# A change to a kernel

A Trainium2 kernel in raw Bass. Each change is traced through the code before it is run; then its result is given, and at the end why.

## The inputs

From the reference program:

~~~python
D_MODEL = 1024
BATCH = 1
SEQ = 256
DEPTH = 1
CHUNK = 64
Q_BLOCK = 128
HEAD_DIM = 64
D_MIX = D_MODEL
SB_HEADS = 8
SB_WIDTH = SB_HEADS * HEAD_DIM
RW_WIDTH = D_MIX - SB_WIDTH
RW_HEADS = RW_WIDTH // HEAD_DIM
DECAY_LORA = 64
AAA_LORA = 64
GATE_LORA = 128
RW_PROJ = 3 * RW_WIDTH + DECAY_LORA + AAA_LORA + GATE_LORA
PROJ_WIDTH = 3 * SB_WIDTH + RW_PROJ
D_FF = 2816
FFN_HALF = 0.5
RMS_EPS = 1e-6
LNX_EPS = 64e-5
GRID_W = 64
CTX_LEN = 256
EPS = 1e-6
N_HEADS = 8
HEAD_DIM_2 = D_MODEL // 16
QK_W = N_HEADS * 2 * HEAD_DIM_2
V_W = N_HEADS * 2 * HEAD_DIM_2
ATTN_SCALE = HEAD_DIM_2 ** -0.5
ROT_FREQS = HEAD_DIM_2 // 4
ROPE_BASE = 10000.0
LAMBDA_STD = 0.1
F_GROUPS = 4
F_GROUP_DIM = D_MODEL // 8
F_W = F_GROUPS * F_GROUP_DIM
Q_OFF = 0
K_OFF = Q_OFF + QK_W
V_OFF = K_OFF + QK_W
F_OFF = V_OFF + V_W
GA_OFF = F_OFF + F_W
GF_OFF = GA_OFF + D_MODEL
PROJ_W = GF_OFF + D_MODEL
N_GROUPS = 4
EXPERTS_PER_GROUP = 4
N_EXPERTS = N_GROUPS * EXPERTS_PER_GROUP
def setup_inputs(seed=0):
    out = dict(first_inputs(seed))
    for name, value in second_inputs(seed + 1).items():
        if name != "x":
            out[name + "_2"] = value
    return out
def setup_inputs(seed=0):
    import zlib
    import numpy as np
    out = dict(_drawn_inputs(seed))
    spreads = {}
    factors = {'sb_q_norm': 3.624,
     'sb_k_norm': 3.914,
     'rw_w2': 5.597,
     'rw_a0': 3.681,
     'rw_k_k': 4.615,
     'rw_k_a': 3.308,
     'rw_ln_w': 3.91,
     'rw_ln_b': 8.0,
     'norm_ffn2': 3.319,
     'b_mod_2': 3.524,
     'norm1_g_2': 8.0,
     'norm2_g_2': 6.545,
     'lam_q1_2': 64.0,
     'lam_k1_2': 64.0,
     'lam_q2_2': 5.192,
     'lam_k2_2': 4.702,
     'subln_g_2': 8.0,
     'b_router_group_2': 8.0,
     'b_router_expert_2': 8.0,
     'final_g_2': 8.106}
    for name, (base, spread) in spreads.items():
        noise = np.random.default_rng([zlib.crc32(name.encode()), seed]).standard_normal(out[name].shape)
        drawn = base * np.exp(spread * noise) if base else spread * noise
        out[name] = __import__('jax').numpy.asarray(drawn.astype(out[name].dtype))
    for name, factor in factors.items():
        out[name] = (out[name] * factor).astype(out[name].dtype)
    return out
~~~

## The kernel

This version passes the check below. Parts that the changes do not touch are left out, as marked.

~~~python
from contextlib import ExitStack
import numpy as np
import concourse.bass as bass
from concourse import mybir
P = 128
F32 = mybir.dt.float32
F32R = mybir.dt.float32r
U32 = mybir.dt.uint32
ACT = mybir.ActivationFunctionType
ALU = mybir.AluOpType
AX_X = mybir.AxisListType.X
T = 256
TT = T // P
D = 1024
KT = D // P
# ... lines 16 to 28 left out
RING = 6
HI_RING = 3
CONSTS = {}
def _columns(name, n, _at=[0]):
    CONSTS[name] = (_at[0], n)
    _at[0] += n
    return _at[0]
for _n, _w in (("ident", 128), ("eps", 2), ("ones", 128), ("dft_d", 256), ("dft_n", 1024), ("iota", 64), ("rev", 16), ("fold", 32), ("half", 2), ("neg_half", 2),
               ("causal", 384), ("head_mean", 128), ("neg_tri", 128), ("neg_ones", 128), ("causal_add", 384),
               ("levels", 6 * 64), ("strict", 64), ("incl", 64), ("cos", 256), ("sin", 256), ("eye_st", 64)):
    N_CONST = _columns(_n, _w)
# ... lines 40 to 56 left out
    put("eps", np.tile([EPS, LNX_EPS], (P, 1)))
# ... lines 58 to 116 left out
def build(nc, a, out):
    ctx = ExitStack()
    with ctx:
        shared = {
# ... lines 121 to 141 left out
            "dve_once": [("first_lo", 2), ("mu_rest", 1), ("q_gain", 1), ("ctx_lo", 1), ("n4_lo", 1),
# ... lines 143 to 148 left out
        for what, count, tags in (("ss", 2, ("n1", "n2", "n3", "ctx", "n4", "n5", "n6")),
                                  ("root", 2, ("n1", "n2", "n3", "ctx", "n4", "n5", "n6")),
                                  ("scaled", 2, ("n1", "n2", "n3", "ctx", "n4", "n5")),
                                  ("turned", 4, ("n1", "n2", "n3", "ctx", "n4", "n5")),
                                  ("cols_a", 4, ("ctx", "n4", "n5")),
                                  ("cols_v", 4, ("ctx", "n4", "n5")),
# ... lines 155 to 163 stand in the diff
            for name, n in events:
                base[name] = (group, count)
                count += n
        def S(name):
            group = base.get(name, (name, 0))[0]
            if group not in sems:
                sems[group] = ctx.enter_context(nc.semaphore(group))
            return sems[group]
        def W(name, n):
            before = base.get(name, (name, 0))[1]
            return S(name), n + before if before else n
        def sb(name, shape):
            return ctx.enter_context(nc.sbuf_tensor(name, shape, F32))
# ... lines 177 to 181 left out
        cst, cst_r = with_r("cst", [P, N_CONST])
# ... lines 183 to 190 left out
        ps = ctx.enter_context(nc.psum_tensor("ps", [P, 8, 512], F32))
# ... lines 192 to 194 left out
        def V(name, i=0):
            at, _ = VEC_AT[name]
            return vec[:, at + i:at + i + 1]
# ... lines 198 to 203 left out
        ident, ones, head_mean = C("ident"), C("ones"), C("head_mean")
# ... lines 205 to 239 left out
        def win_hi(j):
            block = (23, 21, 17, 25, None, 23, 25, None, 4, 25, 7, None, 5)[j]
            whole = gb_r[:, :, :].rearrange("p g n -> p (g n)") if block is None else AR(block, SLOT)
            return whole.rearrange("p (k n) -> p k n", k=KT)
        def hi_cols(n):
            return hi(n).rearrange("p (k n) -> p k n", k=KT)
        def lo_cols(n):
            return lo(n).rearrange("p (k n) -> p k n", k=KT)
        def hi_rows(n):
            return hi(n).rearrange("p (k n) -> p k n", k=2)
        def lo_rows(n):
            return lo(n).rearrange("p (k n) -> p k n", k=2)
        def at(static, it, per):
            return static if it is None else it * per + static
        def last_first(last, fs):
            if last:
# ... lines 256 to 261 stand in the diff
        N_WMOD = N_WIN + 13
        N_WOUT = N_WMOD + 24
        N_FFN2 = N_WOUT + 4
        N_WIN2 = N_FFN2 + 3 * FFC
        N_GATES = N_WIN2 + 14
        N_FO = N_WIN2 + 22
# ... lines 268 to 287 left out
        h_lo, h_hi = hall_r[:, 0], hall_r[:, 1]
        xn = A(25, 2048).rearrange("p (t n) -> p t n", t=TT)
# ... lines 290 to 368 left out
        pick_t = cst_r[:, past + 1588:past + 1844].rearrange("p (t n) -> p t n", t=TT)
        pos_tab, gate_tab = A(4, 144), A(4, 136, 144)
        n_rounds = A(4, 1, 280)
        rt = lambda j, n=32: A(8, n, 32 * j)
        first_eps = small[:, 71:72]
        EPS_COL, LNX_COL = C("eps")[:, 0:1], C("eps")[:, 1:2]
# ... lines 375 to 380 stand in the diff
        w_dn = a["w_exp_down_2"].rearrange("e (c p k) n -> e c p k n", c=2, p=P)
        w_cols = {k: a[k].rearrange("(k p) n -> p k n", p=P) for k in
                  ("ffn1_gate", "ffn1_up", "w_in", "ffn2_gate", "ffn2_up", "w_mod_2", "w_in_2", "w_attn_out_2")}
        w_rows = {k: a[k].rearrange("(k p) n -> p k n", p=P) for k in
                  ("ffn1_down", "w_out", "ffn2_down", "w_out_2")}
        @block.sync
        def _(sp):
            def load(n, src, it=None, per=0):
                if n >= RING:
                    sp.wait_ge(*W("w_used", at(n - RING + 1, it, per)))
                view = slot(n).rearrange("p (k n) -> p k n", k=src.shape[1])
                sp.dma_start(view, src).then_inc(S(f"w_in_slot{n % RING}"), 16)
# ... lines 393 to 396 left out
            def ffn(n0, tag):
                def chunk(i, it=None):
                    if n0 + n_gate(i) == N_FFN1 and it is None:
                        sp.dma_start(cols(N_FFN1)[:, KT // 2:KT, :], w_cols["ffn1_gate"][:, KT // 2:KT, 0:256]).then_inc(
                            S(f"w_in_slot{N_FFN1 % RING}"), 16)
                    else:
                        load(n0 + n_gate(i), c256(tag + "_gate", at(i, it, 2)), it, 6)
                    load(n0 + n_up(i), c256(tag + "_up", at(i, it, 2)), it, 6)
                    if i >= 1:
# ... lines 406 to 411 stand in the diff
                for i in range(FFN_PEEL + 2 * FFN_LOOP, FFC):
                    chunk(i)
                load(n0 + n_down(FFC - 1), r256(tag + "_down", FFC - 1))
            for t in range(TT):
                sp.dma_start(x[:, t, :], a["x"][t * P:(t + 1) * P, :]).then_inc(S(f"x_in{t}"), 16)
            sp.dma_start(cols(N_FFN1)[:, 0:KT // 2, :], w_cols["ffn1_gate"][:, 0:KT // 2, 0:256]).then_inc(
                S("first_in"), 16)
            ffn(N_FFN1, "ffn1")
            for j, c in enumerate([6 + c for c in RW_ORDER] + list(range(6))):
# ... lines 421 to 426 stand in the diff
            ffn(N_FFN2, "ffn2")
            W2_ORDER = (4, 5, 6, 7, 0, 1, 2, 3) + tuple(range(8, 22))
            for j, c in enumerate(W2_ORDER):
                load(N_WIN2 + j, c256("w_in_2", c))
            for c in range(2):
                load(N_FO + c, w_four[:, :, c * 512:(c + 1) * 512])
            for c in range(4):
                load(N_AO + c, c256("w_attn_out_2", c))
            sp.wait_ge(*W("w_used", N_FO))
            for at_, n, name in ((0, 4, "w_router_group_2"), (4, 16, "w_router_expert_2")):
                for c in range(2):
                    sp.dma_start(w_route[:, 4 * c:4 * c + 4, at_:at_ + n],
                                 a[name].rearrange("(c p k) n -> c p k n", c=2, p=P)[c]).then_inc(S("route_in"), 16)
            sp.dma_start(row_f, a["rows"][:, 0:1044]).then_inc(S("route_in"), 16)
            def load_expert(m, four, u=0):
                w, c = (w_gu[m // 4], m % 4 // 2) if m < 8 else (w_dn, m % 4 // 2)
                src = w.rearrange("(q i) c p k n -> q i c p k n", i=4)[bass.ds(four, 1), 2 * u + m % 2, c, :, :, :].squeeze(0)
                sp.dma_start(exp_slot(m, u).rearrange("p (k n) -> p k n", k=src.shape[1]), src).then_inc(
                    exp_loaded(m, u)[0], 16)
            def next_ones(pair, u, four):
                for m in range(TWICE, PAIR):
                    sp.wait_ge(*W("w_used", nth(N_EXP + m + 1, pair, u, PAIR)))
                    load_expert(m, four, 1 - u)
            def second_ones(pair, u, four):
                for m in range(TWICE):
                    sp.wait_ge(*W("w_used", nth(N_EXP + m + 1, pair, u, PAIR)))
                    load_expert(m, four, u)
            sp.wait_ge(*W("att_a", 16))
# ... lines 455 to 457 left out
            sp.wait_ge(*W("w_used", N_FO + 2))
            load_expert(7, 0)
            sp.wait_ge(*W("y_four", 2))
# ... lines 461 to 463 left out
            for m in range(RING):
                sp.wait_ge(*W("w_used", N_EXP + m - RING + 1))
                load_expert(m, 0)
                if m == 1:
                    sp.wait_ge(*W("y_mix", 4))
# ... lines 469 to 471 left out
            sp.wait_ge(*W("w_used", N_AO + 4))
            load_expert(0, 0, 1)
            sp.wait_ge(*W("x4_done", 4))
            load_expert(1, 0, 1)
            sp.wait_ge(*W("logits_t", 2))
            load_expert(2, 0, 1)
            sp.wait_ge(*W("gathered", 1))
            sp.wait_ge(*W("n5_scaled", 2))
            load_expert(3, 0, 1)
            sp.dma_start(gb[:, 0, :], a["rows"][:, 0:D].broadcast_to([P, D])).then_inc(S("final_gain"), 16)
# ... lines 482 to 490 left out
            sp.wait_ge(*W("rounds", 1))
# ... lines 492 to 499 left out
            for t in range(TT):
                sp.wait_ge(*W("final", t + 1))
                sp.dma_start(out[t * P:(t + 1) * P, :], xn[:, t, :]).then_inc(S("stored"), 16)
            sp.wait_ge(*W("stored", 16 * 2))
        @block.gpsimd
        def _(pool):
# ... lines 506 to 513 left out
            pool.wait_ge(*W("w_used", N_FFN1 + 3 * FFC))
# ... lines 515 to 542 left out
        def _(pe):
            def weight(n, it=None, per=0):
                pe.wait_ge(*W(f"w_in_slot{n % RING}", at(16 * (n // RING + 1), it, 16 * per // RING)))
            def split_weight(n, it=None, per=0):
                pe.wait_ge(*W("w_lo", at(n_split(n) + 1, it, per)))
            def mm(out_, lhsT, rhs, start=True, stop=True, group=False):
                return pe.matmul(out_, lhsT, rhs, start=start, stop=stop, skip_group_check=group)
            def norm_transposes(tag, b0=0, src=None):
                for t in range(TT):
                    pe.wait_ge(*W(tag + "_scaled", t + 1))
                    for k in range(KT):
                        if t == 1 and k == KT // 2 and tag in norm_after:
                            pe.wait_ge(*W(tag + "_scaled", 3))
                        m = pe.transpose(ps[:, b0 + k // 2, (k % 2) * T + t * P:(k % 2) * T + (t + 1) * P],
# ... lines 557 to 562 stand in the diff
            def mm3(out_, w, h, start=True, stop=True, group=False):
                for i, j in ((0, 0), (1, 0), (0, 1)):
                    m = pe.matmul(out_, w[i], h[j], start=start and i + j == 0, stop=stop and j == 1,
                                  skip_group_check=group)
                return m
# ... lines 568 to 594 stand in the diff
                    m.then_inc(S("w_used"), 1)
                def down(i, it=None):
                    n = n0 + n_down(i)
                    split_weight(n, it, 6)
                    pe.wait_ge(*W(tag + "_hidden", at(i + 1, it, 2)))
                    if i == 0 and tag == "f2":
                        normed("ctx")
                    for f, t, hs_ in last_first(i == FFC - 1, range(2)):
                        for h in hs_:
                            m = mm3(ps[:, 4 + 2 * t + h, :],
                                    [z[:, i % 2, f, t * P:(t + 1) * P] for z in (hid_hi, hid_lo)],
                                    [w[:, f, h * 512:(h + 1) * 512] for w in (hi_rows(n), lo_rows(n))],
                                    start=i == 0 and f == 0, stop=i == FFC - 1 and f == 1, group=True)
                        if i == FFC - 1 and (f, t + h) == (1, 1):
                            m.then_inc(S("row_part"), 1)
                    m.then_inc(S("w_used"), 1)
# ... lines 611 to 629 left out
            def out_rows(n0, c, fs=range(2)):
# ... lines 631 to 639 left out
                if f == 1:
                    m.then_inc(S("w_used"), 1)
            def mod_part(i):
                vec_, part = divmod(i, 4)
# ... lines 644 to 656 left out
                m.then_inc(S("w_used"), 1)
            def mod_turned():
                pe.wait_ge(*W("mod_kept", 3))
                pe.wait_ge(*W("y_centred", 2))
                for q, vec_ in enumerate(MOD_VECTORS[:2]):
                    for h in range(2):
                        pe.transpose(ps[:, 0, q * 256 + h * P:q * 256 + (h + 1) * P],
                                     mod_rows[:, 256 * vec_ + h * P:256 * vec_ + (h + 1) * P], ident)
                for q, vec_ in enumerate(MOD_VECTORS[2:]):
                    by_four = mod_rows[:, 256 * vec_:256 * (vec_ + 1)].rearrange("p (n k) -> p k n", k=4)
                    for k in range(4):
                        for h in range(2):
                            m = mm(ps[h * HD:(h + 1) * HD, 1, 16 * q + 4 * k:16 * q + 4 * k + 4], by_four[:, k, :],
                                   ident.rearrange("p (j r) -> p j r", j=4)[:, :, 0])
                m.then_inc(S("mod_turned"), 1)
            pe.wait_ge(*W("c_zero", 2))
            zeros = c_pad[:, :, :].rearrange("p k n -> p (k n)")
# ... lines 674 to 686 stand in the diff
                if j >= 4:
                    pe.wait_ge(*W("win_copied", j - 3))
# ... lines 689 to 698 stand in the diff
                                    start=k == 0, stop=k == KT - 1)
                        else:
                            m = mm3(ps[:, j % 4, f * T:(f + 1) * T], [z[:, k, f * P:(f + 1) * P] for z in w],
                                    [h_hi[:, k, :], h_lo[:, k, :]], start=k == 0, stop=k == KT - 1)
                m.then_inc(S("w_used"), 1)
            lora_w, lora_a, lora_g = small_w["w2"], small_w["a2"], small_w["g2"]
# ... lines 705 to 808 left out
            def inv(level, t, what):
# ... lines 810 to 813 left out
                for h in range(8):
                    i = 8 * t + h
                    w, r, bank = {"x": (level_a[level % 2], inv_t, t if level else 7), "t": (inv_tt, inv_x, 4),
# ... lines 817 to 824 left out
                m.then_inc(S("inv_" + what), 1)
# ... lines 826 to 906 left out
            out_rows(N_WOUT, 0, (0,))
            pe.wait_ge(*W("y_sq", 2))
            four(2, lambda o, k: mm(o, head_mean, sq[:, k, :]), "y_var")
            out_rows(N_WOUT, 0, (1,))
            out_rows(N_WOUT, 1)
            mod_turned()
# ... lines 913 to 921 stand in the diff
                split_weight(n)
                if j >= 4:
                    pe.wait_ge(*W("ctx_copied", 3))
                    pe.wait_ge(*W("w2_copied", j - 1))
                b0 = 6 if j == 3 else 2 * (j % 2)
                if group == "v":
                    for t in range(4):
                        for k in range(KT):
                            m = mm3(ps[:, b0 + t // 2, (t % 2) * 256:(t % 2 + 1) * 256],
                                    [z[:, t // 2, k, (t % 2) * P:(t % 2 + 1) * P] for z in (both_hi, both_lo)],
                                    [hi_cols(n)[:, k, :], lo_cols(n)[:, k, :]], start=k == 0, stop=k == KT - 1)
# ... lines 933 to 943 left out
                m.then_inc(S("w_used"), 1)
# ... lines 945 to 973 left out
            def gate(h, f):
# ... lines 975 to 982 left out
                if f:
                    m.then_inc(S("w_used"), 1)
# ... lines 985 to 1048 left out
            for c in range(2):
# ... lines 1050 to 1056 left out
                m.then_inc(S("w_used"), 1)
            for c in range(4):
# ... lines 1059 to 1067 left out
                m.then_inc(S("w_used"), 1)
            for c in range(4):
# ... lines 1070 to 1083 left out
                m.then_inc(S("w_used"), 1)
# ... lines 1085 to 1117 left out
            def scatter(n, h, sem=None):
                for t in range(TT):
                    for j, y in enumerate((y_hi, y_lo)):
                        if t == 0:
                            pe.wait_ge(*W(("y_hi", "y_lo")[j], n(h + 1, 2)))
                        m = mm(ps[:, 4 + 2 * t + h, :], pick_t[:, t, :], y[:, h, :], start=False, stop=False,
                               group=True)
# ... lines 1125 to 1148 left out
            def turn(pair, u):
                n = lambda a, per=1: nth(a, pair, u, per)
                for w in range(2):
                    for c in range(2):
# ... lines 1153 to 1158 left out
                        for k in range(4):
                            for e in range(2):
# ... lines 1161 to 1163 left out
                                if k == 3:
                                    m.then_inc(S("w_used"), 1)
# ... lines 1166 to 1196 left out
                for c in range(2):
# ... lines 1198 to 1200 left out
                    for f in range(2):
                        for h in range(2):
                            for e in range(2):
# ... lines 1204 to 1207 left out
                                if f == 1 and h == 1:
                                    m.then_inc(S("w_used"), 1)
# ... lines 1210 to 1218 left out
        def _(act):
            def f(out_, in_, func, **kw):
                return act.activation(out_, in_, func, **kw)
            def fetch(func):
                f(small[:, 70:71], EPS_COL, func)
            def norm(tag):
                for t in range(TT):
                    first = tag == "n1"
                    act.wait_ge(*(W(f"x_in{t}", 16) if first else W(norm_after[tag], 2 + t)))
                    if t and not first:
                        half, rest = x[:, t, 0:512], x[:, t, 512:1024]
                        f(xn[:, t, 0:512], half, ACT.Square, accum_out=halves_ss[:, 0:1]).then_inc(S(tag + "_ss"), 1)
                        act.wait_ge(*W(tag + "_ss", 2))
                        f(half_mean[:, 0:1], halves_ss[:, 0:1], ACT.Identity, scale=1.0 / D, bias=EPS_COL).then_inc(
                            S(tag + "_ss"), 1)
                        act.wait_ge(*W(norm_after[tag], 4))
                        f(xn[:, t, 512:1024], rest, ACT.Square, accum_out=halves_ss[:, 1:2]).then_inc(
                            S(tag + "_ss"), 1)
                        act.wait_ge(*W(tag + "_ss", 4))
                        f(rstd[:, t:t + 1], halves_ss[:, 1:2], ACT.Sqrt, scale=1.0 / D,
                          bias=half_mean[:, 0:1]).then_inc(S(tag + "_root"), 1)
                    else:
                        f(xn[:, t, :], x[:, t, :], ACT.Square, accum_out=ssum[:, t:t + 1]).then_inc(
                            S(tag + "_ss"), 1)
                        act.wait_ge(*W(tag + "_ss", t + 1))
                        f(rstd[:, t:t + 1], ssum[:, t:t + 1], ACT.Sqrt, scale=1.0 / D,
                          bias=first_eps if first else EPS_COL).then_inc(S(tag + "_root"), 1)
            def norm_cols(tag, gain, shift=None, b0=0, c=1):
                for k in range(4, 8):
                    act.wait_ge(*W(tag + "_turned", k // 2 + 1))
                    f(hall[:, c, k, :], ps[:, b0 + k // 2, (k % 2) * T:(k % 2 + 1) * T], ACT.Identity,
# ... lines 1250 to 1258 stand in the diff
                    if n < N_GATES + 2:
                        act.wait_ge(*W("roped", 8))
                    else:
                        act.wait_ge(*W("w_used", n - 1))
# ... lines 1263 to 1269 stand in the diff
            f(small[:, 70:71], first_eps, ACT.Sqrt)
            norm("n1")
            for g in range(2):
                act.wait_ge(*(W(f"w_in_slot{N_FFN1 % RING}", 16) if g else W("first_in", 16)))
                f(hi_cols(N_FFN1)[:, 4 * g:4 * g + 4, :], cols(N_FFN1)[:, 4 * g:4 * g + 4, :], ACT.Copy).then_inc(
# ... lines 1275 to 1281 stand in the diff
            f(vec[:, c0:c0 + 16], vec[:, c0:c0 + 16], ACT.Silu).then_inc(S("c_silu"), 1)
            def ffn(n0, tag):
                def chunk(i, it=None):
                    act.wait_ge(*W("w_used", at(n0 + n_gate(i) + 1, it, 6)))
                    if i >= 2:
                        act.wait_ge(*W(tag + "_hidden", at(i - 1, it, 2)))
                    f(sg[:, i % 2, :], ps[:, 2 * (i % 2), :], ACT.Silu).then_inc(S(tag + "_silu"), 1)
                    for n in ffn_chunks(i):
                        split(n0 + n + HI_RING, it, 6)
# ... lines 1291 to 1299 left out
            ffn(N_FFN1, "f1")
            def high_in(j):
                n = N_WIN + j
                act.wait_ge(*W(f"w_in_slot{n % RING}", 16 * (n // RING + 1)))
                f(win_hi(j), cols(n), ACT.Copy).then_inc(S("win_hi"), 1)
            high_in(0)
# ... lines 1306 to 1315 stand in the diff
            def copy_out(j):
                act.wait_ge(*W("w_used", N_WIN + j + 1))
                bank = ps[:, j % 4, :].rearrange("p (f n) -> p f n", f=2)
                if j < 7:
                    if j == 0:
                        act.wait_ge(*W("mu_rest", 1))
                    for g in range(2):
                        tile = 2 * RW_ORDER[j] + g
                        m = f(mixed(j, g), bank[:, g, :], ACT.Copy, scale=mu_rest[:, tile:tile + 1])
# ... lines 1325 to 1330 left out
                f(o, bank, ACT.Copy).then_inc(S("win_copied"), 1)
# ... lines 1332 to 1337 left out
            for k in range(4):
                act.wait_ge(*W("lora_w", k // 2 + 1))
                f(sig_w[:, k, :], ps[:, 4 + k // 2, (k % 2) * T:(k % 2 + 1) * T], ACT.Sigmoid,
                  bias=V("rw_w0", k)).then_inc(S("sig_w"), 1)
            for k in range(4):
                act.wait_ge(*W("lora_a", k // 2 + 1))
                f(av[:, k, :], ps[:, 6 + k // 2, (k % 2) * T:(k % 2 + 1) * T], ACT.Sigmoid,
                  bias=V("rw_a0", k)).then_inc(S("sig_a"), 1)
            copy_out(2)
            act.wait_ge(*W("cum", 1))
            f(w_in_, cum, ACT.Exp, scale=-DECAY).then_inc(S("decays"), 1)
            f(w_inv, cum, ACT.Exp, scale=DECAY).then_inc(S("decays"), 1)
            act.wait_ge(*W("cum", 2))
            f(w_ex, sig_w, ACT.Exp, scale=-DECAY).then_inc(S("decays"), 1)
            act.wait_ge(*W("decays", 1))
            f(w_end, w_in_.rearrange("p k (c n) -> p k c n", n=CH)[:, :, :, CH - 1], ACT.Copy).then_inc(
# ... lines 1354 to 1358 left out
            for h in range(2):
                act.wait_ge(*W("lora_g", h + 1))
                f(g_rw[:, 2 * h:2 * h + 2, :], ps[:, 4 + h, :].rearrange("p (f n) -> p f n", f=2),
                  ACT.Copy).then_inc(S("g_copied"), 1)
# ... lines 1363 to 1366 left out
            f(sq, banks(6), ACT.Sqrt, scale=float(HD)).then_inc(S("kk_norm"), 1)
# ... lines 1368 to 1386 left out
            for t in range(TT):
                act.wait_ge(*W("b_turned", t + 1))
                f(b_tok[:, t, :], ps[:, 4 + t, :], ACT.Copy).then_inc(S("b_tok"), 1)
# ... lines 1390 to 1394 left out
            for t in range(TT):
                act.wait_ge(*W("k_turned", t + 1))
                f(k_tok[:, t, :], ps[:, 6 + t, :], ACT.Copy).then_inc(S("k_tok"), 1)
# ... lines 1398 to 1402 left out
            def sb_exp(j, part):
                f(part, part, ACT.Exp, scale=-1.0).then_inc(S("sb_exp"), 1)
            def sb_log(j, part):
                act.wait_ge(*W("sb_exp", j + 1))
                f(part, part, ACT.Ln, bias=1.0).then_inc(S("sb_ln"), 1)
            def sb_weights(g):
                for j, part in enumerate((sb_a[:, g], sb_b[:, :, 2 * g:2 * g + 2, :])):
                    act.wait_ge(*W("sb_expo", 2 * g + j + 1))
                    f(part, part, ACT.Exp).then_inc(S("sb_att"), 1)
            def keep_mod(b):
                act.wait_ge(*W("w_used", N_WMOD + 8 * (b + 1)))
                f(mod_rows[:, 512 * b:512 * (b + 1)], ps[:, 6 + b % 2, :], ACT.Copy).then_inc(S("mod_kept"), 1)
# ... lines 1415 to 1434 left out
            for level in range(1, 6):
# ... lines 1436 to 1438 left out
                for t in range(TT):
# ... lines 1440 to 1444 left out
                    f(inv_x[:, 8 * t:8 * t + 8, :], ps[:, t, :].rearrange("p (i n) -> p i n", n=CH),
                      ACT.Copy).then_inc(S("x_kept"), 1)
            keep_mod(1)
            for c in range(NCH):
# ... lines 1449 to 1451 left out
                f(rhs_z[rows_, c % 2, :], ps[rows_, 0, :], ACT.Copy).then_inc(S("rhs_kept"), 1)
                act.wait_ge(*W("rec_y", c + 1))
                f(y_rw[:, :, c * CH:(c + 1) * CH], ps[:, 2 + c % 2, 0:256].rearrange("p (k n) -> p k n", k=4),
                  ACT.Copy).then_inc(S("y_kept"), 1)
# ... lines 1456 to 1481 left out
            def ctx_columns():
                act.wait_ge(*W("mod_cols", 3))
                act.wait_ge(*W("ctx_turned", 4))
                for k in range(4, 8):
                    f(ctx_h[:, k, :], ps[:, 4 + k // 2, (k % 2) * T:(k % 2 + 1) * T], ACT.Identity,
                      scale=mod(5, k), bias=mod(4, k)).then_inc(S("ctx_cols_a"), 1)
                act.wait_ge(*W("ctx_cols_v", 4))
                act.wait_ge(*W("ctx_cols_a", 4))
                f(both_hi[:, 0], ctx_h, ACT.Copy).then_inc(S("ctx_high"), 1)
            def ctx_keys(j):
                act.wait_ge(*W("ctx_part", j + 1))
                f(k_all[:, 2 * j:2 * j + 2, 0:T], ps[:, j, :].rearrange("p (f n) -> p f n", f=2), ACT.Copy).then_inc(
# ... lines 1494 to 1507 left out
            def keep_product(j):
# ... lines 1509 to 1513 left out
                if j < 8:
                    if j >= 2:
                        act.wait_ge(*W("roped", j - 1))
                    f(rope_raw[j % 2], halves(3 + j) if j < 3 else ps[:, 6:8, T:2 * T] if j == 3 else halves(b0),
                      ACT.Copy).then_inc(S("w2_copied"), 1)
                elif j < 12:
                    f(v_all[:, :, (j - 8) * 256:(j - 7) * 256], banks(b0), ACT.Copy).then_inc(S("w2_copied"), 1)
                else:
                    o = f_t if j < 14 else ga if j < 18 else gf
                    first = 2 * ((j - 12) % 2 if j < 14 else (j - 14) % 4)
                    f(o[:, first:first + 2, :], halves(b0), ACT.Copy).then_inc(S("w2_copied"), 1)
# ... lines 1525 to 1537 left out
            def keep_head(h):
                act.wait_ge(*W("att_o", h + 1))
                f(heads[:, :, h, :], ps[:, 1, 0:T].rearrange("p (t n) -> p t n", t=TT), ACT.Copy).then_inc(
# ... lines 1541 to 1550 left out
            for h in range(8):
# ... lines 1552 to 1559 left out
                for t in range(TT):
# ... lines 1561 to 1563 left out
                    f(att_t[h % 2][:, :, t * P:(t + 1) * P], ps[:, 2 + t, :].rearrange("p (k n) -> p k n", k=4),
                      ACT.Copy).then_inc(S("att_t"), 1)
# ... lines 1566 to 1572 left out
            f(heads_rms, heads_ss, ACT.Sqrt, scale=1.0 / P, bias=EPS_COL).then_inc(S("heads_root"), 1)
            act.wait_ge(*W("att_turned", 16))
            for t in (1, 0):
                for g in range(2):
                    act.wait_ge(*W("dft_1", 2 * (1 - t) + g + 1))
                    f(dft_mid[:, t, 2 * g:2 * g + 2, :], halves(2 * t + g), ACT.Copy).then_inc(S("dft_mid"), 1)
            def heads_high(j):
                act.wait_ge(*W("heads_turned", j + 1))
                f(heads_hi[:, 2 * j:2 * j + 2, :], halves(4 + j), ACT.Copy, scale=small[:, 44:45]).then_inc(
# ... lines 1582 to 1588 left out
            for g in range(2):
# ... lines 1590 to 1592 left out
                f(four_t[:, 2 * g:2 * g + 2, :], halves(g), ACT.Copy).then_inc(S("four_t"), 1)
                act.wait_ge(*W("four_t", g + 1))
                f(four_hi[:, 2 * g:2 * g + 2, :], four_t[:, 2 * g:2 * g + 2, :], ACT.Copy).then_inc(S("four_hi"), 1)
# ... lines 1596 to 1602 left out
            for c in range(4):
# ... lines 1604 to 1606 left out
                f(y_mix_hi[:, s2, :], y_mix[:, s2, :], ACT.Copy).then_inc(S("y_mix_hi"), 1)
            act.wait_ge(*W("w_used", N_AO))
            for o in (y_hi, y_lo):
                f(o, cst[:, 0:1024].rearrange("p (h n) -> p h n", h=2), ACT.Copy, scale=0.0).then_inc(S("y_zero"), 1)
            f(pick_t, cst[:, 0:256].rearrange("p (t n) -> p t n", t=TT), ACT.Copy, scale=0.0).then_inc(S("y_zero"), 1)
# ... lines 1612 to 1616 left out
            f(logit_bias, ps[:, 7, 0:20], ACT.Copy).then_inc(S("route_c0"), 1)
            for t in range(TT):
                act.wait_ge(*W("x4_done", 2 * t + 2))
                f(xn[:, t, :], x[:, t, :], ACT.Square, accum_out=ssum[:, t:t + 1]).then_inc(S("n5_ss"), 1)
                act.wait_ge(*W("n5_ss", t + 1))
                f(rstd[:, t:t + 1], ssum[:, t:t + 1], ACT.Sqrt, scale=1.0 / D, bias=EPS_COL).then_inc(
                    S("n5_root"), 1)
                if t == 0:
                    for c in range(2):
                        act.wait_ge(*W("n5_turned", c + 1))
                        f(x4_t[:, 4 * c:4 * c + 4, 0:P], ps[:, 4 + c, :].rearrange("p (k n) -> p k n", k=4),
                          ACT.Copy).then_inc(S("n5_cols_a"), 1)
            act.wait_ge(*W("logits_t", 1))
            f(logits_t[:, 0:P], ps[:, 0, 0:P], ACT.Copy).then_inc(S("logits_kept_a"), 1)
            for t in range(TT):
                act.wait_ge(*W("n5_inv", t + 1))
                f(xn[:, t, :].rearrange("q (c k p) -> q c k p", c=2, k=4),
                  x[:, t, :].rearrange("q (c p k) -> q c k p", c=2, k=4), ACT.Copy,
                  scale=rstd[:, t:t + 1]).then_inc(S("n5_scaled"), 1)
# ... lines 1636 to 1642 left out
            def select(ks):
                for k in ks:
                    f(h_sel[:, k], ps[:, 3, (k % 2) * T:(k % 2 + 1) * T].rearrange("p (u n) -> p u n", u=2),
                      ACT.Identity, scale=mod(3, k), bias=mod(2, k)).then_inc(S("h_sel_a"), 1)
# ... lines 1647 to 1650 left out
            f(xn_hi, xn, ACT.Copy).then_inc(S("xn_hi"), 1)
            def turn(pair, u):
                n = lambda a, per=1: nth(a, pair, u, per)
                act.wait_ge(*W("w_used", n(N_EXP + 4, 12)))
# ... lines 1655 to 1659 left out
                f(hs_t, ps[:, 0, :].rearrange("p (k n) -> p k n", k=4), ACT.Copy).then_inc(S("hs_t"), 1)
# ... lines 1661 to 1663 left out
                for h in range(2):
                    act.wait_ge(*W("y_full", n(h + 3, 2)))
                    f(y_hi[:, h, :], y_e[:, h, :], ACT.Copy).then_inc(S("y_hi"), 1)
# ... lines 1667 to 1670 left out
            for h in range(2):
                for t in range(TT):
# ... lines 1673 to 1680 left out
                    else:
                        act.wait_ge(*W("n6_mean", t + 1))
                        f(rstd[:, t:t + 1], halves_ss[:, 2 + t:3 + t], ACT.Sqrt, scale=1.0 / D,
                          bias=half_mean[:, t:t + 1]).then_inc(S("n6_root"), 1)
        @block.vector
        def _(v):
            steps = [0]
            def link(ins):
                steps[0] += 1
                ins.then_inc(S("v_step"), 1)
                v.wait_ge(*W("v_step", steps[0]))
            stt, ts, tt = v.scalar_tensor_tensor, v.tensor_scalar, v.tensor_tensor
            def norm_rows(tag):
# ... lines 1694 to 1700 stand in the diff
                v.wait_ge(*W("w_hi", at(n_split(n) + 1, it, per)))
# ... lines 1702 to 1710 stand in the diff
                    src = ps[:, b0 + k // 2, (k % 2) * T:(k % 2 + 1) * T]
                    o = hall[:, c, k, :]
                    if shift:
                        m = ts(o, src, gain(k), shift(k), ALU.mult, ALU.add)
                    else:
                        m = ts(o, src, gain(k), None, ALU.mult)
                    m.then_inc(S(tag + "_cols_v"), 1)
            def add_rows(tag, used, scale):
                parts_of = {"x1_done": 0, "x2_done": 2, "x3_done": 4}
                for t, h in ((0, 0), (0, 1), (1, 0), (1, 1)):
                    v.wait_ge(*(W("row_part", parts_of[tag] + t + 1) if t + h < 2 else W("w_used", used)))
                    s = slice(h * 512, (h + 1) * 512)
                    stt(x[:, t, s], ps[:, 4 + 2 * t + h, :], scale, x[:, t, s], ALU.mult, ALU.add).then_inc(S(tag), 1)
            def ffn(n0, tag):
                def chunk(i, it=None):
# ... lines 1726 to 1728 left out
                    v.wait_ge(*W("w_used", at(n0 + n_up(i) + 1, it, 6)))
                    v.wait_ge(*W(tag + "_silu", at(i + 1, it, 2)))
                    if i >= 2:
                        v.wait_ge(*W("w_used", at(n0 + n_down(i - 2) + 1, it, 6)))
# ... lines 1733 to 1739 left out
                    tt(h_low, h, h_high, ALU.subtract).then_inc(S(tag + "_hidden"), 1)
# ... lines 1741 to 1754 left out
            for g in range(2):
                part = slice(4 * g, 4 * g + 4)
                v.wait_ge(*W("w_hi" if g else "first_hi", 1))
                tt(lo_cols(N_FFN1)[:, part, :], raw_cols(N_FFN1)[:, part, :], hi_cols(N_FFN1)[:, part, :],
                   ALU.subtract).then_inc(S("w_lo" if g else "first_lo"), 1)
# ... lines 1760 to 1762 left out
            v.wait_ge(*W("w_hi", 2))
            for g in range(2):
                half_ = slice(g * P, (g + 1) * P)
                tt(lo_cols(n)[:, :, half_], raw_cols(n)[:, :, half_], hi_cols(n)[:, :, half_], ALU.subtract).then_inc(
# ... lines 1767 to 1771 left out
            def mod_columns():
                for q, r, j, gain in ((0, 0, 0, None), (0, 1, 4, None), (1, 0, 1, "norm1_g_2"),
# ... lines 1774 to 1776 left out
                    if q < 2:
                        turned = ps[:, 0, q * 256:(q + 1) * 256].rearrange(
# ... lines 1779 to 1781 left out
                    else:
                        for h in range(2):
                            half_ = slice(h * HD, (h + 1) * HD)
                            turned = ps[half_, 1, 16 * (q - 2):16 * (q - 1)].rearrange(
# ... lines 1786 to 1788 left out
                    if gain:
                        g0 = VEC_AT[gain][0]
                        link(m)
                        stt(c_, c_, 1.0, vec[:, g0:g0 + 8], ALU.add, ALU.mult).then_inc(S("mod_cols"), 1)
            def low_in(j):
                n = N_WIN + j
                v.wait_ge(*W("win_hi", j + 1))
                tt(lo_cols(n), slot(n).rearrange("p (k n) -> p k n", k=KT), win_hi(j), ALU.subtract).then_inc(S("win_lo_v"), 1)
# ... lines 1797 to 1801 left out
            v.wait_ge(*W("consts", 16))
            ts(small[:, 20:21], V("sb_q_norm"), 0.125, None, ALU.mult).then_inc(S("q_gain"), 1)
# ... lines 1804 to 1820 left out
            tt(sig_w, cum, sig_w, ALU.subtract).then_inc(S("cum"), 1)
# ... lines 1822 to 1824 left out
            for k in range(4):
                ts(kk[:, k, :], xk[:, k, :], V("rw_k_k", k), None, ALU.mult).then_inc(S("kk_raw"), 1)
# ... lines 1827 to 1843 left out
            stt(kk, kk, 1.0, sq, ALU.mult, ALU.mult).then_inc(S("kk_unit"), 1)
# ... lines 1845 to 1854 left out
            v.wait_ge(*W("w_used", N_WIN + 3))
            for j, src, scale, w in ((0, kk, "neg_half", w_ex), (1, xr, "half", w_in_)):
                for q in range(2):
                    stt(arz[:, q, :, :, j, :].rearrange("p k c n -> p (k c) n"), chunks(src),
                        C(scale)[:, q:q + 1], chunks(w), ALU.mult, ALU.mult).then_inc(S("arz"), 1)
# ... lines 1860 to 1862 left out
            stt(bonus, banks(4), float(HD), xv, ALU.mult, ALU.mult).then_inc(S("bonus_v"), 1)
# ... lines 1864 to 1867 left out
            stt(q_sb, q_raw, small[:, 20:21], sb_sq_q, ALU.mult, ALU.mult).then_inc(S("q_ready"), 1)
# ... lines 1869 to 1876 left out
            stt(kn, kn, V("sb_k_norm"), sb_sq_k, ALU.mult, ALU.mult).then_inc(S("kn"), 1)
# ... lines 1878 to 2190 left out
            turned = lambda m: m.rearrange("p (t e) -> p e t", t=TT)
# ... lines 2192 to 2302 left out
~~~

## The check

Each version is built for the chip and then run in the instruction-level simulator with its race detector on. The run must end, and the outputs must be finite and agree with the reference within bounds. A version can fail by a data race, a semaphore race, a deadlock, NaN or inf, wrong values, a read of memory that it has not written, or a refusal by the build. The simulator fills memory that was never written with NaN and refuses most reads of bytes that still belong to an earlier tile. The race detector takes semaphore waits and drains, with what follows from them, as order. Queue order serves between TensorE's matmuls and transposes, except in the row-tile case below; on another engine it does not order a compute instruction's write after an earlier compute instruction's read, whatever the distance. It also counts as data races, when nothing orders them, two engines on one PSUM bank and 32-partition quadrant, reads included; two matmuls from different row tiles of one tiling mode into one bank and quadrant; and two Pool instructions in which different Q7 cores both read or both write the same 16 partitions, the cores being counted from each operand's start partition. A wait on an engine's compute instruction covers its earlier compute instructions. Most reads of SBUF or PSUM bytes last written under another tensor's name are refused, padding included.

## Change 1, to the kernel above

~~~diff
--- before.py
+++ after.py
@@ -155,9 +155,10 @@
                                   ("hi", 8, ("n1", "n2", "n3")), ("lo", 8, ("n1", "n2", "n3")),
                                   ("silu", FFC, ("f1", "f2")), ("hidden", FFC, ("f1", "f2")),
                                   ("prod", FFC, ("f1", "f2")), ("hid_hi", FFC, ("f1", "f2"))):
-            in_parts = {"ss": 4, "scaled": 3}
-            shared["each_" + what] = [
-                (f"{tag}_{what}", in_parts.get(what, count) if tag in ("n2", "n3", "n4") else count) for tag in tags]
+            in_parts = {("ss", "n2"): 4, ("ss", "n3"): 4, ("ss", "n4"): 4,
+                        ("scaled", "n1"): 3, ("scaled", "n2"): 3, ("scaled", "n3"): 3, ("scaled", "n4"): 3,
+                        ("turned", "n1"): 7, ("turned", "n2"): 7, ("turned", "n3"): 7}
+            shared["each_" + what] = [(f"{tag}_{what}", in_parts.get((what, tag), count)) for tag in tags]
         sems, base = {}, {}
         for group, events in shared.items():
             count = 0
@@ -256,6 +257,8 @@
                 return [(f, 0, (0, 1)) for f in fs] + [(f, 1, (h,)) for h in range(2) for f in fs]
             return [(f, t, (0, 1)) for f in fs for t in range(TT)]
         tag_of_norm = {"f1": "n1", "f2": "n3"}
+        def turned_at(k):
+            return ps[:, (4, 5, 6, 7, 1, 2, 3, 3)[k], T * (k == KT - 1):T * (k == KT - 1) + T]
         norm_after = {"n2": "x1_done", "n3": "x2_done", "n4": "x3_done", "n5": "x4_done"}
         N_FFN1 = 0
         N_WIN = N_FFN1 + 3 * FFC
@@ -375,6 +378,7 @@
         def banks(b0):
             return ps[:, b0:b0 + 2, :].rearrange("p b (f n) -> p (b f) n", f=2)
         gate_row = nc.dram_tensor("gate_row", (1, 2, D), F32, kind="Internal").ap()
+        early = CONSTS["ident"][1] + CONSTS["eps"][1]
         block = ctx.enter_context(nc.Block())
         w_four = a["w_four_out_2"].rearrange("(k p) n -> p k n", p=P)
         w_gu = [a[k].rearrange("e (c p k) n -> e c p k n", c=2, p=P) for k in ("w_exp_gate_2", "w_exp_up_2")]
@@ -406,6 +410,8 @@
                         load(n0 + n_down(i - 1), r256(tag + "_down", at(i - 1, it, 2)), it, 6)
                 for i in range(FFN_PEEL):
                     chunk(i)
+                if n0 == N_FFN1:
+                    sp.dma_start(cst[:, early:], a["consts"][:, early:]).then_inc(S("consts"), 16)
                 with sp.Fori(0, FFN_LOOP) as it:
                     chunk(FFN_PEEL, it)
                     chunk(FFN_PEEL + 1, it)
@@ -421,6 +427,9 @@
                 load(N_WIN + j, c256("w_in", c))
             for i in range(24):
                 vec_, part = divmod(i, 4)
+                if 7 <= i <= 17:
+                    n = N_WMOD + i - 1
+                    sp.wait_ge(*W(f"w_in_slot{n % RING}", 16 * (n // RING + 1)))
                 load(N_WMOD + i, w_cols["w_mod_2"][:, 2 * part:2 * part + 2, vec_ * D:(vec_ + 1) * D])
             for c in range(4):
                 load(N_WOUT + c, r256("w_out", c))
@@ -557,6 +566,34 @@
                                          (xn if src is None else src)[:, t, k * P:(k + 1) * P], ident)
                         if t == TT - 1 and k % 2:
                             m.then_inc(S(tag + "_turned"), 1)
+            def turn_apart(tag):
+                for t in range(TT):
+                    pe.wait_ge(*W(tag + "_scaled", t + 1))
+                    for k in range(KT):
+                        if t == 1 and k == KT // 2:
+                            pe.wait_ge(*W(tag + "_scaled", 3))
+                        m = pe.transpose(turned_at(k)[:, t * P:(t + 1) * P], xn[:, t, k * P:(k + 1) * P], ident)
+                        if t == TT - 1 and k != KT - 2:
+                            m.then_inc(S(tag + "_turned"), 1)
+            def outward(tag, bank, w_hi_, w_lo_, by, low_half=None):
+                for k0 in range(0, KT, by):
+                    ks = range(k0, k0 + by)
+                    f_of = lambda w, k, f: w[:, k, f * P:(f + 1) * P]
+                    out_ = lambda f: ps[:, bank, f * T:(f + 1) * T]
+                    for k in ks:
+                        pe.wait_ge(*W(tag + "_hi", k + 1))
+                        for f in range(2):
+                            mm(out_(f), f_of(w_hi_, k, f), h_hi[:, k, :], start=k == 0 and f == 0, stop=False, group=True)
+                    if low_half is not None:
+                        pe.wait_ge(*low_half[k0 // by])
+                    for k in ks:
+                        for f in range(2):
+                            mm(out_(f), f_of(w_lo_, k, f), h_hi[:, k, :], start=False, stop=False, group=True)
+                    for k in ks:
+                        pe.wait_ge(*W(tag + "_lo", k + 1))
+                        for f in range(2):
+                            m = mm(out_(f), f_of(w_hi_, k, f), h_lo[:, k, :], start=False, stop=k == KT - 1, group=True)
+                m.then_inc(S("w_used"), 1)
             def normed(tag):
                 pe.wait_ge(*W(tag + "_cols_v", 4))
                 pe.wait_ge(*W(tag + "_cols_a", 4))
@@ -568,27 +605,29 @@
             def ffn(n0, tag):
                 def half(n, bank, it, first=False):
                     if n == N_FFN1:
-                        for k in range(KT):
-                            pe.wait_ge(*W("n1_lo", k + 1))
-                            if k % (KT // 2) == 0:
-                                pe.wait_ge(*(W("w_lo", 1) if k else W("first_lo", 1)))
-                            for f in range(2):
-                                m = mm3(ps[:, bank, f * T:(f + 1) * T],
-                                        [w[:, k, f * P:(f + 1) * P] for w in (hi_cols(n), lo_cols(n))],
-                                        [h_hi[:, k, :], h_lo[:, k, :]], start=k == 0 and f == 0, stop=k == KT - 1,
-                                        group=True)
+                        pe.wait_ge(*W("first_hi", 1))
+                        outward("n1", bank, hi_cols(n), lo_cols(n), KT // 2, [W("first_lo", 1), W("w_lo", 1)])
+                        return
+                    if n == N_FFN1 + 1:
+                        pe.wait_ge(*W("w_hi", 2))
+                        for f in range(2):
+                            out_ = ps[:, bank, f * T:(f + 1) * T]
+                            for z in (h_hi, h_lo):
+                                for k in range(KT):
+                                    mm(out_, hi_cols(n)[:, k, f * P:(f + 1) * P], z[:, k, :],
+                                       start=k == 0 and z is h_hi, stop=False)
+                            pe.wait_ge(*(W("w_lo", 2) if f else W("first_lo", 2)))
+                            for k in range(KT):
+                                m = mm(out_, lo_cols(n)[:, k, f * P:(f + 1) * P], h_hi[:, k, :], start=False,
+                                       stop=k == KT - 1)
                         m.then_inc(S("w_used"), 1)
                         return
-                    if n == N_FFN1 + 1:
-                        pe.wait_ge(*W("first_lo", 2))
-                    else:
-                        split_weight(n, it, 6)
+                    split_weight(n, it, 6)
+                    if first:
+                        outward(tag_of_norm[tag], bank, hi_cols(n), lo_cols(n), 1)
+                        return
                     for f in range(2):
-                        if n == N_FFN1 + 1 and f == 1:
-                            split_weight(n)
                         for k in range(KT):
-                            if first and f == 0:
-                                pe.wait_ge(*W(tag_of_norm[tag] + "_lo", k + 1))
                             m = mm3(ps[:, bank, f * T:(f + 1) * T],
                                     [w[:, k, f * P:(f + 1) * P] for w in (hi_cols(n), lo_cols(n))],
                                     [h_hi[:, k, :], h_lo[:, k, :]], start=k == 0, stop=k == KT - 1)
@@ -674,13 +713,13 @@
             for i in range(8):
                 mm(ps[:, 3, 0:256], zeros[:, 0:P], zeros)
             pe.wait_ge(*W("ident_in", 16))
-            norm_transposes("n1", 4)
+            turn_apart("n1")
             for i in range(2):
                 m = mm(ps[:, 3, 0:256], zeros[:, 0:P], zeros)
             m.then_inc(S("zeros_read"), 1)
             ffn(N_FFN1, "f1")
             pe.wait_ge(*W("consts", 16))
-            norm_transposes("n2", 4)
+            turn_apart("n2")
             def project(j, token_major=False):
                 n = N_WIN + j
                 pe.wait_ge(*W("win_lo_v", j + 1))
@@ -689,10 +728,11 @@
                 if 4 <= j < 11:
                     pe.wait_ge(*W("shifted", j - 3))
                 w = [win_hi(j), lo_cols(n)]
+                if j == 0:
+                    outward("n2", 0, win_hi(0), lo_cols(n), 1)
+                    return
                 for f in range(2):
                     for k in range(KT):
-                        if j == 0 and f == 0:
-                            pe.wait_ge(*W("n2_lo", k + 1))
                         if token_major:
                             m = mm3(ps[:, j % 4, f * 256:(f + 1) * 256],
                                     [z[:, k, f * P:(f + 1) * P] for z in (h_hi, h_lo)], [z[:, k, :] for z in w],
@@ -913,9 +953,9 @@
             pe.wait_ge(*W("rw_out", 1))
             out_rows(N_WOUT, 2)
             out_rows(N_WOUT, 3)
-            norm_transposes("n3", 4)
             pe.wait_ge(*W("mod_cols", 3))
             pe.wait_ge(*W("y_root", 1))
+            turn_apart("n3")
             ffn(N_FFN2, "f2")
             def product(j, group):
                 n = N_WIN2 + j
@@ -1250,9 +1290,8 @@
                       scale=gain(k), bias=shift(k) if shift else 0.0).then_inc(S(tag + "_cols_a"), 1)
             def norm_cols_hi(tag, gain, ks=range(KT)):
                 for k in ks:
-                    act.wait_ge(*W(tag + "_turned", k // 2 + 1))
-                    f(h_hi[:, k, :], ps[:, 4 + k // 2, (k % 2) * T:(k % 2 + 1) * T], ACT.Copy,
-                      scale=gain(k)).then_inc(S(tag + "_hi"), 1)
+                    act.wait_ge(*W(tag + "_turned", min(k + 1, KT - 1)))
+                    f(h_hi[:, k, :], turned_at(k), ACT.Copy, scale=gain(k)).then_inc(S(tag + "_hi"), 1)
             def split(n, it=None, per=0):
                 act.wait_ge(*W(f"w_in_slot{n % RING}", at(16 * (n // RING + 1), it, 16 * per // RING)))
                 if N_GATES <= n < N_FO:
@@ -1263,7 +1302,6 @@
                 elif n_split(n) >= HI_RING and not N_FFN2 <= n < N_FFN2 + HI_RING and n != N_WIN2 + 2:
                     act.wait_ge(*W("w_used", at(n - HI_RING + 1, it, per)))
                 f(hi(n), slot(n), ACT.Copy).then_inc(S("w_hi"), 1)
-            early = CONSTS["ident"][1] + CONSTS["eps"][1]
             act.dma_start(cst[:, 0:early], a["consts"][:, 0:early]).then_inc(S("ident_in"), 16)
             act.dma_start(vec[:, :], a["vectors"]).then_inc(S("vec_in"), 16)
             act.wait_ge(*W("c_zero", 1))
@@ -1275,7 +1313,6 @@
                     S("w_hi" if g else "first_hi"), 1)
                 act.wait_ge(*W("vec_in", 16))
                 norm_cols_hi("n1", lambda k: V("norm_ffn1", k), range(4 * g, 4 * g + 4))
-            act.dma_start(cst[:, early:], a["consts"][:, early:]).then_inc(S("consts"), 16)
             split(N_FFN1 + 1)
             split(N_FFN1 + 2)
             c0 = VEC_AT["c_2"][0]
@@ -1306,10 +1343,10 @@
             high_in(1)
             fetch(ACT.Sqrt)
             norm("n2")
+            norm_cols_hi("n2", lambda k: V("norm_mix", k))
             act.dma_start(small_w["w2"][0:64, :], a["rw_w2"]).then_inc(S("small_w"), 16)
             act.dma_start(small_w["a2"][64:128, :], a["rw_a2"]).then_inc(S("small_w"), 16)
             act.dma_start(small_w["g2"], a["rw_g2"]).then_inc(S("small_w"), 16)
-            norm_cols_hi("n2", lambda k: V("norm_mix", k))
             high_in(2)
             high_in(3)
             high_in(4)
@@ -1694,7 +1731,7 @@
                 for t in range(TT):
                     v.wait_ge(*W(tag + "_root", t + 1))
                     link(v.reciprocal(rstd[:, t:t + 1], rstd[:, t:t + 1]))
-                    for part in ((slice(0, 512), slice(512, 1024)) if t and tag != "n1" else (slice(0, D),)):
+                    for part in ((slice(0, 512), slice(512, 1024)) if t else (slice(0, D),)):
                         ts(xn[:, t, part], x[:, t, part], rstd[:, t:t + 1], None, ALU.mult).then_inc(
                             S(tag + "_scaled"), 1)
             def split(n, it=None, per=0):
@@ -1702,9 +1739,9 @@
                 tt(lo(n), slot(n), hi(n), ALU.subtract).then_inc(S("w_lo"), 1)
             def norm_cols_lo(tag, gain, ks=range(KT)):
                 for k in ks:
-                    v.wait_ge(*W(tag + "_hi", (k // 2 + 1) * 2))
-                    stt(h_lo[:, k, :], ps[:, 4 + k // 2, (k % 2) * T:(k % 2 + 1) * T], gain(k), h_hi[:, k, :],
-                        ALU.mult, ALU.subtract).then_inc(S(tag + "_lo"), 1)
+                    v.wait_ge(*W(tag + "_hi", k + 1 if k < KT - 2 else KT))
+                    stt(h_lo[:, k, :], turned_at(k), gain(k), h_hi[:, k, :], ALU.mult, ALU.subtract).then_inc(
+                        S(tag + "_lo"), 1)
             def norm_cols(tag, gain, shift=None, b0=0, c=1):
                 for k in range(4):
                     v.wait_ge(*W(tag + "_turned", k // 2 + 1))
~~~

### Trace

1. Hunks in order.
- Shared counts: `turned` becomes 7 for n1 to n3, `scaled` 3 for n1 to n4, `ss` 4 for n2 to n4.
- `turned_at(k)`: PSUM banks (4,5,6,7,1,2,3,3), 256 columns each. Only k=7 starts at column 256.
- `early` moves above the block. The DMA of `cst[:, early:]` moves from ACT to SP, after the peeled chunks.
- SP gains waits on `w_in_slot*` for 7 <= i <= 17 among the `w_mod_2` loads.
- PE gains `turn_apart` and `outward`. The first gate, the first up, the later first gate and project 0 are rewritten.
- PE calls `turn_apart` for n1, n2 and n3; for n3 it moves after the waits on `mod_cols` and `y_root`.
- ACT `norm_cols_hi` and DVE `norm_cols_lo` read `turned_at(k)` with new waits.
- ACT's small_w DMAs move after `norm_cols_hi("n2")`. DVE splits the n1 scaling for t=1.

2. Counts. In `turn_apart`, `if t == TT - 1 and k != KT - 2` gives increments at k=0,1,2,3,4,5,7: seven, as the table says. ACT waits `min(k + 1, KT - 1)`: k=0 needs 1, k=5 needs 6, k=6 and 7 need 7. Bank 3 holds both k=6 and k=7, so waiting for the seventh keeps ACT off bank 3 while its transposes run. `scaled` for n1: t=0 one increment, t=1 two, total 3; PE waits 1, then 2, then 3 at k=4 of t=1. All consistent.

3. ACT against DVE on the turned banks. DVE waits `k + 1 if k < KT - 2 else KT`. At k=0 ACT has finished bank 4 and may be reading bank 5. At k=5 (bank 2) it needs hi 6, and ACT may then be in bank 3. At k=6 and 7 it needs 8, when ACT has left bank 3. No two engines of this pair meet in one bank.

4. Who else uses banks 1, 2 and 3 around n1? Before the call stands `for i in range(8): mm(ps[:, 3, 0:256], zeros[:, 0:P], zeros)`; these precede the transposes on the same engine. After the call stand the unchanged lines:
`for i in range(2): m = mm(ps[:, 3, 0:256], zeros[:, 0:P], zeros)` and `m.then_inc(S("zeros_read"), 1)`.
The target is bank 3, columns 0 to 255, all 128 partitions. `turned_at(6)` is `ps[:, 3, 0:256]`, the same bytes. Formerly n1 was turned into banks 4 to 7 (`norm_transposes("n1", 4)`), so these fillers touched nothing live.

5. Does anything hold the two fillers until the readers finish? PE's order is: transposes t=1 k=0..7, the seventh `n1_turned` increment on k=7, then two `mm` with no `pe.wait_ge` between. ACT at k=6 waits only for `n1_turned` 7 and then reads bank 3 with `f(h_hi[:, k, :], turned_at(k), ...)`. The increment of k=7 covers PE instructions up to k=7, not the fillers behind it. No ACT or DVE wait on `zeros_read` is visible in the norm code, and PE waits on nothing of `n1_hi` or `n1_lo` until `outward`, which comes after the fillers. So PE's write and ACT's read of the same bytes are unordered. DVE's reads at k=6 and 7 follow ACT's hi 8, which says nothing of the fillers either.

6. The Trainium skill's PSUM page says that TensorE writing and another engine reading one bank and quadrant at once is a collision, which software must guard by semaphore per bank and quadrant. Even ACT's read of k=7, in other columns, meets the fillers in bank 3. The values suffer too: `mm` defaults to `start=True`, so columns 0 to 255 are overwritten with zero and the k=6 part of h would be lost whenever the fillers run first.

7. Accumulation in `outward`. `start=k == 0 and f == 0` clears the bank's bits once. The f=1 half's first matmul finds clear bits and overwrites, and the rest add. The three products hi·hi, lo·hi and hi·lo are all present. `w_used` is incremented once, as before. The first up projection starts each f separately; f=0 is finished by the time f=1 clears the bits, and data stay. This closes.

8. Bank reuse after n1 inside the FFN: up of chunk 0 follows `outward`, which waits for `n1_lo` 8, so all turned banks are read by then. For n2, PE waits for `n2_scaled`, which follows `x1_done` through ACT's norm and DVE. DVE's reads of the up banks are earlier in its program, and it waited for silu for ACT's reads of bank 2. Project 0 writes bank 0 and takes `n2_lo` 8 before project 1 reaches bank 1. Sound.

9. n3: bank 1 was read by the `mod_columns` lines, and `pe.wait_ge(*W("mod_cols", 3))` now stands before `turn_apart("n3")`. The remaining readers of banks 2 and 3 there lie partly in omitted lines.

10. The `consts` DMA: SP increments `consts` by 16, and PE and DVE still wait 16 before use. n1 needs only `ident`, and `EPS_COL` also lies below `early`. `early` is defined ahead of both engines' uses. The added SP waits concern loads already issued by SP itself (i-1 was issued in the preceding trip, or earlier), so they cannot block for ever.

11. Weighing. The bookkeeping is consistent, and no deadlock appears. The fault met first is in n1: the filler matmuls write bank 3 with no order against ACT's reads of `turned_at(6)` and `turned_at(7)`. It does not depend on timing, because the detector judges by waits. Lost values in k=6 would be a later consequence. The forecast is a data race on PSUM bank 3.

Verdict before the run: it fails with a data race (chance of passing: 4 in 100).

### Result

The version failed with a data race.

~~~text
PsumBankConflict: PSUM bank conflict (core 0): Activation READ(ps) and the earlier PE WRITE(ps) both use PSUM bank 3, partitions 0-31, and nothing orders them: the earlier instruction is PE instruction #26 and engine Activation is only synchronized with PE instructions through #24.
Prior Instruction I-860 :  PE Matmult out=[dt.float32@ps_set+1536:[[4096, 128], [1, 256]]] in=[dt.float32@c_pad_set:[[256, 128], [1, 256]], dt.float32@c_pad_set:[[256, 128], [1, 128]]] start_tensor_calc=True stop_tensor_calc=True tile_size=(128, 128) tile_position=(0, 0)  update:S[zeros_read]++1
Current Instruction I-7306 : ACT Activation wait:S[each_turned]>=7 out=[dt.float32r@hall_r_51_set+3584:[[4096, 128], [1, 256]]] in=[dt.float32@ps_set+1536:[[4096, 128], [1, 256]], 0, dt.float32@vec_set+6:[[157, 128], [1, 1]], 0] func=ActivationFunctionType.Copy  update:S[each_hi]++1
~~~

## Trying a fix

Step 5 found it: PE instruction #26 is the second `mm` into `ps[:, 3, 0:256]`, updating `zeros_read`, while the Activation read at `each_turned` >= 7 covers PE only through #24, the k=7 transpose. The fillers need a bank that nobody reads then; bank 0 is outside `turned_at`.

~~~diff
--- before.py
+++ after.py
@@ -716,5 +716,5 @@
             turn_apart("n1")
             for i in range(2):
-                m = mm(ps[:, 3, 0:256], zeros[:, 0:P], zeros)
+                m = mm(ps[:, 0, 0:256], zeros[:, 0:P], zeros)
             m.then_inc(S("zeros_read"), 1)
             ffn(N_FFN1, "f1")
~~~

Bank 0 has no reader before the first gate's silu. The first `outward` matmul there comes later on PE with `start=True`, clearing the bits, so the fillers' zeros are overwritten in both halves. The eight earlier fillers precede the transposes in PE order and may stay in bank 3. No semaphore count changes. The remaining risk is a hidden second fault, chiefly n3's reuse of banks 1 to 3, whose earlier readers are partly left out. Chance of passing: 84 in 100.

The patched version passed the check.

The run confirms that the order holds with the two late fillers in bank 0; the patched version was not run on a chip. The patch cures the fault, adds no wait and gives up no part of the change. The try's "overwritten in both halves" is off: the fillers write `ps[:, 0, 0:256]`, the f=0 half only, so the f=1 half holds no zeros of theirs. Its bits are clear when its first matmul writes it. The check shows no other fault.

## Why change 1 failed

The deciding rule, in the message and on the Trainium skill's PSUM page as the trace cites it, is that two engines on one PSUM bank and quadrant need a semaphore between them, and an increment covers no instruction behind its own. Before the change n1 was turned into banks 4 to 7, so bank 3 held nothing live.

A chip would be harmed (not run): a collision gives an error and wrong data. Even without an overlap in time, a filler that finishes before ACT's or DVE's read replaces the k=6 columns with zeros.

The trace in hindsight. The forecast was right. Steps 4 and 5 decided it, and both hold. Step 6's overwriting of k=6 follows from the code and was not seen in a run.

Step 9's remaining readers of banks 2 and 3, and step 8's DVE reads of the up banks, rest partly on left-out lines. The patched version keeps those lines unchanged and passes, which settles them for the simulator only, as it does the `outward` accumulation of step 7 and the SP waits of step 10. The trace named no second independent fault, and none showed.

To carry over. When a change moves data to other PSUM banks, list every unchanged access to those banks, dummy matmuls included. Each one on another engine must be ordered before or after the moved reads and writes in the same bank and quadrant. An increment does not order what its engine issues behind it; such a write needs its own order against the readers on another engine, for instance a wait for them, or another bank or quadrant.
